# A change to a kernel

A Trainium2 kernel in Tile for eight cores. Each change is traced through the code before it is run; then its result is given, and at the end why.

## The inputs

From the reference program:

~~~python
D_MODEL = 2048
BATCH = 1
SEQ = 1024
DEPTH = 1
D_MIX = D_MODEL
D_HGRN = D_MIX // 2
D_GLA = D_MIX - D_HGRN
HGRN_DK = 128
HGRN_HEADS = D_HGRN // HGRN_DK
HGRN_DV = D_HGRN // HGRN_HEADS
GLA_HEADS = 4
GLA_DK_TOTAL = D_GLA // 2
GLA_DK = GLA_DK_TOTAL // GLA_HEADS
GLA_DV = D_GLA // GLA_HEADS
GLA_GATE_RANK = 16
GLA_GATE_TAU = 16.0
PLE_DIM = 256
CHUNK = 64
EPS = 1e-6
IN_SPLITS = [D_HGRN, D_HGRN, D_HGRN, D_HGRN,
             GLA_DK_TOTAL, GLA_DK_TOTAL, D_GLA, D_GLA,
             GLA_GATE_RANK]
D_IN = sum(IN_SPLITS)
kernel_name = "hgrn2_gla_parallel_heads_ple"
_drawn_inputs = setup_float32
def setup_float32(seed: int = 0) -> dict:
    key = jax.random.key(0)
    ks = jax.random.split(key, 16)
    f32 = jnp.float32
    nrm = lambda k, shape, s: (jax.random.normal(k, shape, f32) * s)
    gain = lambda k, shape: 1.0 + 0.02 * jax.random.normal(k, shape, f32)
    return {
        "x": jax.random.normal(ks[0], (BATCH, SEQ, D_MODEL), f32),
        "p": jax.random.normal(ks[1], (DEPTH, BATCH, SEQ, PLE_DIM), f32),
        "norm_mix_w": gain(ks[2], (DEPTH, D_MODEL)),
        "w_in": nrm(ks[3], (DEPTH, D_MODEL, D_IN), D_MODEL ** -0.5),
        "hgrn_lb": nrm(ks[4], (DEPTH + 1, D_HGRN), 0.1),
        "gla_gate_w2": nrm(ks[5], (DEPTH, GLA_GATE_RANK, GLA_DK_TOTAL), GLA_GATE_RANK ** -0.5),
        "gla_gate_b": nrm(ks[6], (DEPTH, GLA_DK_TOTAL), 0.01),
        "hgrn_norm_w": gain(ks[7], (DEPTH, D_HGRN)),
        "gla_norm_w": gain(ks[8], (DEPTH, D_GLA)),
        "w_out": nrm(ks[9], (DEPTH, D_MIX, D_MODEL), D_MIX ** -0.5),
        "ple_proj": nrm(ks[10], (DEPTH, PLE_DIM, D_MODEL), PLE_DIM ** -0.5),
        "ple_norm_w": gain(ks[11], (DEPTH, D_MODEL)),
        "ple_gate_norm_w": gain(ks[12], (DEPTH, D_MODEL)),
        "ple_gate_w": nrm(ks[13], (DEPTH, D_MODEL, D_MODEL), D_MODEL ** -0.5),
        "ple_gate_b": nrm(ks[14], (DEPTH, D_MODEL), 0.01),
        "final_norm_w": gain(ks[15], (D_MODEL,)),
    }
def setup_float32(seed=0):
    import zlib
    import numpy as np
    out = dict(_drawn_inputs(seed))
    spreads = {}
    factors = {'norm_mix_w': 3.28,
     'hgrn_lb': 8.0,
     'gla_gate_b': 30.002,
     'hgrn_norm_w': 86.989,
     'gla_norm_w': 91.462,
     'ple_norm_w': 200.0,
     'ple_gate_norm_w': 64.0,
     'ple_gate_b': 200.0,
     'final_norm_w': 20.712}
    for name, (base, spread) in spreads.items():
        noise = np.random.default_rng([zlib.crc32(name.encode()), seed]).standard_normal(out[name].shape)
        drawn = base * np.exp(spread * noise) if base else spread * noise
        out[name] = __import__('jax').numpy.asarray(drawn.astype(out[name].dtype))
    for name, factor in factors.items():
        out[name] = (out[name] * factor).astype(out[name].dtype)
    return out
def setup_inputs():
    return {k: jnp.asarray(v).astype(jnp.bfloat16) for k, v in setup_float32(0).items()}
~~~

## The kernel

This version passes the check below.

~~~python
import numpy as np
from concourse import bass, mybir
from concourse.libnrt import PhysicalAddress, get_dma_mask_from_physical, logical_to_physical_core_id
from concourse.kernels.custom_comms.operand import DstId, remote_transfer
BF = mybir.dt.bfloat16
F32 = mybir.dt.float32
U16 = mybir.dt.uint16
ACT = mybir.ActivationFunctionType
OP = mybir.AluOpType
AX = mybir.AxisListType
POOL = mybir.EngineType.Pool
SP = mybir.EngineType.SP
DVE = mybir.EngineType.DVE
PEE = mybir.EngineType.PE
RG = [list(range(8))]
D = 2048
KT = 16
EPS = 1e-6
SCALE = 128.0 ** -0.5
LEVELS = (2, 4, 8, 16, 32, 64)
T = 512
def input_shard_spec():
    return {}
def core_of(arm, r):
    pd = logical_to_physical_core_id(arm.logical - arm.logical % 8 + r, arm.node_id_4, trn_type="TRN2")
    return PhysicalAddress.from_phys(pd), get_dma_mask_from_physical(int(arm) % 128, pd)
def level_masks():
    j = np.arange(128)[:, None]
    i = np.arange(128)[None, :]
    ms = [((j // 2 == i // 2) & (j <= i))]
    for m in (2, 4, 8):
        ms.append((j // (2 * m) == i // (2 * m)) & (j % (2 * m) < m) & (i % (2 * m) >= m))
    return np.stack([m.astype(np.float32) for m in ms], 1)
def halves(t, m):
    v = t.rearrange("p (n two m) -> p n two m", two=2, m=m)
    return v[:, :, 0, :], v[:, :, 1, :]
def kernel(tc, ins, outs):
    nc = tc.nc
    V, S, G, PE = nc.vector, nc.scalar, nc.gpsimd, nc.tensor
    x, out, w_in = ins["x"][0], outs[0][0], ins["w_in"][0]
    pid = nc.partition_id()
    half = pid // 4
    hg = pid % 4
    with (
        tc.sbuf_pool(name="big", bufs=1) as big,
        tc.sbuf_pool(name="one", bufs=1) as one,
        tc.sbuf_pool(name="two", bufs=2) as two,
        tc.psum_pool(name="pacc", bufs=3) as pacc,
        tc.psum_pool(name="ptp", bufs=2) as ptp,
        tc.psum_pool(name="psc", bufs=3) as psc,
    ):
        def acc(shape=(128, 512), dt=F32):
            return pacc.tile(list(shape), dt, name="acc", tag="acc")
        def tps(shape, dt=BF):
            return ptp.tile(list(shape), dt, name="tp", tag="tp")
        def scb(shape=(128, 4, 128), dt=F32):
            return psc.tile(list(shape), dt, name="sc", tag="sc")
        WH, WG, GAT = 0, 32768, 32768 + 25088
        wh = big.tile([128, KT, 1024], BF, name="wh", offset=WH)
        wg = big.tile([128, KT, 784], BF, name="wg", offset=WG)
        xt = [big.tile([128, D], BF, name=f"xt{i}", offset=GAT + 4096 * i) for i in range(4)]
        xs = [big.tile([128, D], BF, name=f"xs{i}", offset=GAT + 16384 + 4096 * i) for i in range(2)]
        idf = big.tile([128, 128], F32, name="idf", offset=GAT + 24576)
        mkf = big.tile([128, 512], F32, name="mkf", offset=GAT + 25088)
        po = big.tile([128, 4, 256], BF, name="po", offset=GAT + 27136)
        scr = big.tile([128, D], BF, name="scr", offset=GAT + 29184)
        UT = GAT + 32896
        SL = UT + 16384
        uT = big.tile([128, KT, T], BF, name="uT", offset=UT)
        def wload(dst, col, n):
            nc.sync.dma_start(out=dst, in_=w_in[:, bass.ds(col, n)].rearrange("(k p) c -> p k c", p=128))
        def xload(i):
            nc.sync.dma_start(out=xt[i][:], in_=x[bass.ds(half * 512 + i * 128, 128), :])
        ident_d = nc.inline_tensor(np.eye(128, dtype=np.float32), name="ident_f32")
        masks_d = nc.inline_tensor(level_masks().reshape(128, 512), name="masks_f32")
        warm = one.tile([1, 8], F32, name="warm")
        V.memset(warm[:], 0.0)
        S.activation(out=warm[:], in_=warm[:], func=ACT.Silu)
        xload(0)
        nc.scalar.dma_start(out=idf[:], in_=ident_d[:, :])
        rows = one.tile([16, 2, 128], BF, name="rows")
        w2 = one.tile([16, 128], BF, name="w2")
        def row(i, n, ap):
            nc.sync.dma_start(out=rows[i:i + n, 1, :], in_=ap.rearrange("(a p) -> a p", p=128))
        nc.scalar.dma_start(out=rows[:, 0, :], in_=ins["norm_mix_w"][0].rearrange("(a p) -> a p", p=128))
        wload(wh[:, :, 0:256], hg * 256 + 2048, 256)
        xload(1)
        xload(2)
        xload(3)
        wload(wh[:, :, 512:768], hg * 256 + 1024, 256)
        wload(wh[:, :, 768:1024], hg * 256, 256)
        for a in range(2):
            row(4 + 2 * a, 2, ins["hgrn_lb"][a, bass.ds(hg * 256, 256)])
        row(8, 2, ins["hgrn_norm_w"][0, bass.ds(hg * 256, 256)])
        row(10, 2, ins["gla_norm_w"][0, bass.ds(hg * 256, 256)])
        row(12, 1, ins["gla_gate_b"][0, bass.ds(hg * 128, 128)])
        row(0, 4, ins["ple_gate_norm_w"][0, bass.ds(hg * 512, 512)])
        nc.sync.dma_start(out=w2[:], in_=ins["gla_gate_w2"][0, :, bass.ds(hg * 128, 128)])
        nc.sync.dma_start(out=mkf[:], in_=masks_d[:, :])
        wload(wg[:, :, 0:256], hg * 256 + 5120, 256)
        nc.sync.dma_start(out=wg[:, :, 256:272], in_=w_in[:, 7168:7184].rearrange("(k p) c -> p k c", p=128))
        wload(wg[:, :, 272:400], hg * 128 + 4608, 128)
        wload(wg[:, :, 400:528], hg * 128 + 4096, 128)
        wload(wh[:, :, 256:512], hg * 256 + 3072, 256)
        wload(wg[:, :, 528:784], hg * 256 + 6144, 256)
        nc.sync.dma_start(out=po[:], in_=ins["p"][0, 0, bass.ds(half * 512, 512), :].rearrange("(b p) c -> p b c", p=128))
        plw = one.tile([128, 2, 512], BF, name="plw")
        nc.sync.dma_start(out=plw[:], in_=ins["ple_proj"][0, :, bass.ds(hg * 512, 512)].rearrange("(k p) c -> p k c", p=128))
        pnw = one.tile([128, 512], BF, name="pnw")
        nc.sync.dma_start(out=pnw[:], in_=ins["ple_norm_w"][0:1, bass.ds(hg * 512, 512)].to_broadcast((128, 512)))
        mhalf = one.tile([128, 4], F32, name="mhalf")
        G.memset(mhalf[:], -0.5)
        def rsqrt_into(dst, src):
            G.tensor_tensor(out=dst, in0=src, in1=mhalf[:, 0:src.shape[1]], op=OP.pow)
        ident = one.tile([128, 128], BF, name="ident")
        V.tensor_copy(out=ident[:], in_=idf[:])
        prf = one.tile([128, 32], F32, name="prf")
        def params(i, n):
            prp = tps((128, 16))
            PE.transpose(prp[:, 0:n], rows[0:n, i, :], ident[0:n, 0:n])
            V.tensor_copy(out=prf[:, 16 * i:16 * i + n], in_=prp[:, 0:n])
        params(0, 16)
        nmw, pgw, gb1 = prf[:, 0:16], prf[:, 16:20], prf[:, 28:29]
        vH = one.tile([128, 4, 256], BF, name="vH")
        vG = one.tile([128, 4, 256], BF, name="vG")
        sz = one.tile([128, 4, 512], BF, name="sz")
        st = one.tile([128, 4, 4], F32, name="st")
        def token_proj(i, w, c, n):
            ps = acc((128, n))
            for k in range(KT):
                PE.matmul(ps[:], lhsT=uT[:, k, i * 128:(i + 1) * 128], rhs=w[:, k, c:c + n], start=(k == 0), stop=(k == KT - 1))
            return ps
        def make_u(i):
            s_ = st[:, i, :]
            S.activation(out=scr[:, 0:1024], in_=xt[i][:, 0:1024], func=ACT.Square, accum_out=s_[:, 0:1])
            if i == 0:
                V.scalar_tensor_tensor(out=scr[:, 1024:2048], in0=xt[i][:, 1024:2048], scalar=1.0, in1=xt[i][:, 1024:2048], op0=OP.mult, op1=OP.mult, accum_out=s_[:, 1:2])
            else:
                S.activation(out=scr[:, 1024:2048], in_=xt[i][:, 1024:2048], func=ACT.Square, accum_out=s_[:, 1:2])
            V.tensor_add(out=s_[:, 2:3], in0=s_[:, 0:1], in1=s_[:, 1:2])
            V.tensor_scalar(out=s_[:, 2:3], in0=s_[:, 2:3], scalar1=1.0 / D, scalar2=EPS, op0=OP.mult, op1=OP.add)
            rsqrt_into(s_[:, 3:4], s_[:, 2:3])
            V.tensor_scalar(out=xs[i % 2][:], in0=xt[i][:], scalar1=s_[:, 3:4], scalar2=None, op0=OP.mult)
            for q2 in range(2):
                tp = scb((128, 8, 128), BF)
                for a in range(8):
                    k = q2 * 8 + a
                    PE.transpose(tp[:, a, :], xs[i % 2][:, k * 128:(k + 1) * 128], ident[:])
                V.tensor_tensor(out=uT[:, q2 * 8:q2 * 8 + 8, i * 128:(i + 1) * 128], in0=tp[:], in1=nmw[:, q2 * 8:q2 * 8 + 8, None].to_broadcast((128, 8, 128)), op=OP.mult)
        with tc.manual_schedule(engines={DVE, POOL}):
            for i in range(4):
                make_u(i)
        for i in range(4):
            ps = token_proj(i, wh, 0, 256)
            S.copy(out=vH[:, i, :], in_=ps[:])
        params(1, 13)
        dl = one.tile([128, 2], F32, name="dl")
        V.tensor_sub(out=dl[:], in0=prf[:, 20:22], in1=prf[:, 22:24])
        lb = one.tile([128, 2], F32, name="lb")
        S.activation(out=lb[:], in_=dl[:], func=ACT.Tanh, scale=0.5)
        V.tensor_scalar(out=lb[:], in0=lb[:], scalar1=0.5, scalar2=0.5, op0=OP.mult, op1=OP.add)
        c0 = one.tile([128, 2], F32, name="c0")
        V.tensor_scalar(out=c0[:], in0=lb[:], scalar1=0.5, scalar2=0.5, op0=OP.mult, op1=OP.add)
        c1 = one.tile([128, 2], F32, name="c1")
        V.tensor_scalar(out=c1[:], in0=lb[:], scalar1=-0.5, scalar2=0.5, op0=OP.mult, op1=OP.add)
        c1n = one.tile([128, 2], F32, name="c1n")
        V.tensor_scalar(out=c1n[:], in0=lb[:], scalar1=0.5, scalar2=-0.5, op0=OP.mult, op1=OP.add)
        nws = one.tile([128, 4], F32, name="nws")
        V.tensor_scalar(out=nws[:, 0:2], in0=prf[:, 26:28], scalar1=SCALE, scalar2=None, op0=OP.mult)
        V.tensor_scalar(out=nws[:, 2:4], in0=prf[:, 24:26], scalar1=SCALE, scalar2=None, op0=OP.mult)
        mk = one.tile([128, 4, 128], U16, name="mk")
        G.tensor_copy(out=mk[:].rearrange("p a b -> p (a b)"), in_=mkf[:])
        Kz = [[one.tile([128, T], BF, name=f"kz{i}{j}") for j in range(2)] for i in range(2)]
        for a in Kz:
            for b in a:
                G.memset(b[:], 0.0)
        Ab = [one.tile([128, 4, 128], BF, name=f"Ab{i}") for i in range(3)]
        for a in Ab:
            G.memset(a[:], 0.0)
        Qi = [one.tile([128, T], BF, name=f"Qi{i}") for i in range(3)]
        Sl = big.tile([128, 4, 512], F32, name="Sl", offset=SL)
        Sb = one.tile([128, 3, 512], BF, name="Sb")
        Sf = [one.tile([128, 256], BF, name=f"Sf{i}") for i in range(2)]
        Sin = [one.tile([128, 256], BF, name=f"Sin{i}") for i in range(2)]
        for s_ in Sin:
            G.memset(s_[:], 0.0)
        Pc = one.tile([128, 3, 4], F32, name="Pc")
        OFF = (256, 384, 0)
        DV = (128, 128, 256)
        def t16(name, bufs=2):
            return two.tile([128, T], BF, name=name, tag=name, bufs=bufs)
        def t32(name, bufs=2):
            return two.tile([128, T], F32, name=name, tag=name, bufs=bufs)
        def feat_proj(w, c):
            ps = acc()
            for k in range(KT):
                PE.matmul(ps[:], lhsT=w[:, k, c:c + 128], rhs=uT[:, k, :], start=(k == 0), stop=(k == KT - 1))
            return ps
        def ladder(hd, q, k, F):
            kev, kod = Kz[hd % 2]
            R = t32("R")
            r = {}
            f0, f1 = halves(F[:], 1)
            r0, r1 = halves(R[:], 1)
            q0, q1 = halves(q[:], 1)
            k0, k1 = halves(k[:], 1)
            Q1 = t16("Q1")
            a0, a1 = halves(Q1[:], 1)
            G.memset(r1, 1.0)
            G.tensor_copy(out=halves(kev[:], 1)[0], in_=k0)
            G.tensor_copy(out=halves(kod[:], 1)[1], in_=k1)
            S.copy(out=a0, in_=q0)
            S.copy(out=r0, in_=f1)
            V.tensor_mul(out=a1, in0=q1, in1=f1)
            V.tensor_mul(out=f1, in0=f1, in1=f0)
            for m in LEVELS:
                X = t16(f"X{m}", 1 if m > 16 else 2)
                x0, x1 = halves(X[:], m)
                f0, f1 = halves(F[:], m)
                r0, r1 = halves(R[:], m)
                q0, q1 = halves(q[:], m)
                k0, k1 = halves(k[:], m)
                n = T // (2 * m)
                V.tensor_mul(out=x0, in0=k0, in1=r0)
                V.tensor_mul(out=x1, in0=q1, in1=f1)
                V.tensor_mul(out=r0, in0=r0, in1=f1[:, :, m - 1:m].to_broadcast((128, n, m)))
                V.tensor_mul(out=f1, in0=f1, in1=f0[:, :, m - 1:m].to_broadcast((128, n, m)))
                r[m] = X
            Ks = t16("Ks", 1)
            V.tensor_mul(out=Ks[:], in0=k[:], in1=R[:])
            V.tensor_mul(out=Qi[hd][:], in0=q[:], in1=F[:])
            V.tensor_copy(out=Pc[:, hd, 0:3], in_=F[:].rearrange("p (c t) -> p c t", t=128)[:, 0:3, 127])
            r.update(kev=kev, kod=kod, Q1=Q1, q=q, Ks=Ks, F=F)
            return r
        def state(hd, r):
            dv = DV[hd]
            v = (vH[:, :, 0:128], vH[:, :, 128:256], vG[:])[hd]
            o = OFF[hd]
            kp = tps((128, 4, 128))
            for c in range(4):
                PE.transpose(kp[:, c, :], r["Ks"][:, c * 128:(c + 1) * 128], ident[:])
            kT = two.tile([128, 4, 128], BF, name="kT", tag="kT", bufs=1)
            S.copy(out=kT[:], in_=kp[:])
            for c2 in range(0, 4, 512 // dv):
                sp = scb((128, 512 // dv, dv))
                for c in range(c2, c2 + 512 // dv):
                    PE.matmul(sp[:, c - c2, :], lhsT=kT[:, c, :], rhs=v[:, c, :], start=True, stop=True)
                for c in range(c2, c2 + 512 // dv):
                    if c == 0:
                        V.tensor_copy(out=Sl[:, 0, o:o + dv], in_=sp[:, 0, :])
                    else:
                        V.scalar_tensor_tensor(out=Sl[:, c, o:o + dv], in0=Sl[:, c - 1, o:o + dv], scalar=r["F"][:, c * 128 + 127:c * 128 + 128], in1=sp[:, c - c2, :], op0=OP.mult, op1=OP.add)
            S.copy(out=Sf[0][:, o - 256:o - 256 + dv] if hd < 2 else Sf[1][:], in_=Sl[:, 3, o:o + dv])
            for c in (1, 2):
                V.tensor_mul(out=Pc[:, hd, c:c + 1], in0=Pc[:, hd, c:c + 1], in1=Pc[:, hd, c - 1:c])
        def carry(hd):
            o, dv = OFF[hd], DV[hd]
            si = Sin[1][:] if hd == 2 else Sin[0][:, o - 256:o - 256 + dv]
            for c in range(3):
                V.scalar_tensor_tensor(out=Sb[:, c, o:o + dv], in0=si, scalar=Pc[:, hd, c:c + 1], in1=Sl[:, c, o:o + dv], op0=OP.mult, op1=OP.add)
        def scores(hd, r):
            A = Ab[hd]
            ch = [slice(c * 128, (c + 1) * 128) for c in range(4)]
            for i, m in enumerate((1, 2, 4, 8)):
                ps = scb()
                for c in range(4):
                    if m == 1:
                        PE.matmul(ps[:, c, :], lhsT=r["kev"][:, ch[c]], rhs=r["Q1"][:, ch[c]], start=True, stop=False)
                        PE.matmul(ps[:, c, :], lhsT=r["kod"][:, ch[c]], rhs=r["q"][:, ch[c]], start=False, stop=True)
                    else:
                        PE.matmul(ps[:, c, :], lhsT=r[m][:, ch[c]], rhs=r[m][:, ch[c]], start=True, stop=True)
                V.copy_predicated(out=A[:], mask=mk[:, i:i + 1, :].to_broadcast((128, 4, 128)), data=ps[:])
            for m in (16, 32, 64):
                ps = scb()
                for c in range(4):
                    PE.matmul(ps[:, c, :], lhsT=r[m][:, ch[c]], rhs=r[m][:, ch[c]], start=True, stop=True)
                for b in range(0, 128, 2 * m):
                    S.copy(out=A[b:b + m, :, b + m:b + 2 * m], in_=ps[b:b + m, :, b + m:b + 2 * m])
        raw, lad = {}, {}
        for hd in range(2):
            ps = feat_proj(wh, 512 + hd * 128)
            th = t32("R")
            S.activation(out=th[:], in_=ps[:], func=ACT.Tanh, scale=0.5)
            F = t32("F")
            V.tensor_scalar(out=F[:], in0=th[:], scalar1=c1[:, hd:hd + 1], scalar2=c0[:, hd:hd + 1], op0=OP.mult, op1=OP.add)
            k_ = t16("k")
            V.tensor_scalar(out=k_[:], in0=th[:], scalar1=c1n[:, hd:hd + 1], scalar2=c1[:, hd:hd + 1], op0=OP.mult, op1=OP.add)
            ps = feat_proj(wh, 768 + hd * 128)
            q_ = t16("q")
            S.activation(out=q_[:], in_=ps[:], func=ACT.Silu)
            raw[hd] = (q_, k_, F)
        lad[0] = ladder(0, *raw[0])
        glr = one.tile([128, 4, 16], BF, name="glr")
        for i in range(4):
            ps = token_proj(i, wg, 0, 272)
            S.copy(out=vG[:, i, :], in_=ps[:, 0:256])
            S.copy(out=glr[:, i, :], in_=ps[:, 256:272])
        glrT_p = tps((16, T))
        for i in range(4):
            PE.transpose(glrT_p[:, i * 128:(i + 1) * 128], glr[:, i, :], ident[:])
        glrT = one.tile([16, T], BF, name="glrT")
        S.copy(out=glrT[:], in_=glrT_p[:])
        Yb = [one.tile([128, 4, 512], BF, name=f"Yb{b}") for b in range(4)]
        Hb = [one.tile([128, 4, 516], U16, name=f"Hb{b}") for b in range(4)]
        Fs = [one.tile([128, 4, 2], U16, name=f"Fs{b}") for b in range(4)]
        gat = [big.tile([128, 8, 512], BF, name=f"gat{b}", offset=GAT + 8224 * b) for b in range(4)]
        lg = acc()
        PE.matmul(lg[:], lhsT=w2[:], rhs=glrT[:], start=True, stop=True)
        ab, mx, mn = [big.tile([128, T], F32, name=f"gt{i}", offset=GAT + 2048 * i) for i in range(3)]
        gb1n = one.tile([128, 1], F32, name="gb1n")
        V.tensor_scalar(out=gb1n[:], in0=gb1, scalar1=-1.0, scalar2=None, op0=OP.mult)
        S.activation(out=ab[:], in_=lg[:], func=ACT.Abs, bias=gb1)
        S.activation(out=mx[:], in_=lg[:], func=ACT.Relu, scale=-1.0, bias=gb1n[:])
        S.activation(out=ab[:], in_=ab[:], func=ACT.Exp, scale=-1.0)
        S.activation(out=ab[:], in_=ab[:], func=ACT.Ln, bias=1.0)
        G.tensor_tensor(out=mn[:], in0=mx[:], in1=ab[:], op=OP.add)
        gF = t32("F")
        S.activation(out=gF[:], in_=mn[:], func=ACT.Exp, scale=-1.0 / 16.0)
        pT_p = scb((128, 2, 512), BF)
        for a in range(2):
            for b in range(4):
                PE.transpose(pT_p[:, a, b * 128:(b + 1) * 128], po[:, b, a * 128:(a + 1) * 128], ident[:])
        pT = one.tile([128, 2, 512], BF, name="pT")
        S.copy(out=pT[:], in_=pT_p[:])
        with tc.collective(replica_groups=RG, shared_outs=[t[:] for t in (*Sin, *Yb, *Hb, *Fs, *gat)], sems=18) as cc:
            def send_state(i):
                for arm in tc.SwitchCoreId([POOL], n=512):
                    me = arm.logical % 8
                    if me < 4:
                        pa, m = core_of(arm, me + 4)
                        cc.remote_dma(Sin[i][:], Sf[i][:], remote_sem=cc.sems[i], pid=pa.pnc, routing_id=pa.rid, dma_engine_mask=m)
                    else:
                        cc.wait_entry_barrier(synchronizes=[])
                        cc.wait_inc(cc.sems[i], 8, acquire=[Sin[i][:]])
            def share(sem, src, dst):
                for arm in tc.SwitchCoreId([POOL], n=512):
                    me = arm.logical % 8
                    tr = []
                    for d in range(4):
                        pa, m = core_of(arm, me - me % 4 + d)
                        assert m == 0xFFFF
                        tr.append(remote_transfer(dst_ids=[DstId(rid=pa.rid, pnc=pa.pnc)], dma_engine_mask=0xF << (4 * d),
                                                  remote_sem=cc.sems[sem].sem, src=src[:], dst=dst[:, me % 4, :]))
                    cc.remote_dma_fused(tr)
                cc.wait_inc(cc.sems[sem], 16, acquire=[dst[:]])
            def z_proj(i, w, c, o):
                ps = token_proj(i, w, c, 256)
                S.activation(out=sz[:, i, o:o + 256], in_=ps[:], func=ACT.Silu)
            state(0, lad[0])
            scores(0, lad[0])
            lad[1] = ladder(1, *raw[1])
            ps_k = feat_proj(wg, 272)
            gk = t16("k")
            S.copy(out=gk[:], in_=ps_k[:])
            ps_q = feat_proj(wg, 400)
            gq = t16("q")
            S.copy(out=gq[:], in_=ps_q[:])
            state(1, lad[1])
            send_state(0)
            scores(1, lad[1])
            lad[2] = ladder(2, gq, gk, gF)
            for hd in range(2):
                carry(hd)
            for i in range(4):
                z_proj(i, wh, 256, 256)
            z_proj(0, wg, 528, 0)
            z_proj(1, wg, 528, 0)
            state(2, lad[2])
            send_state(1)
            scores(2, lad[2])
            z_proj(2, wg, 528, 0)
            z_proj(3, wg, 528, 0)
            carry(2)
            wo = big.tile([128, KT, 512], BF, name="wo", offset=WH)
            gw = big.tile([128, KT, 512], BF, name="gw", offset=WH + 16384)
            nc.sync.dma_start(out=wo[:], in_=ins["w_out"][0, :, bass.ds(hg * 512, 512)].rearrange("(k p) c -> p k c", p=128))
            nc.sync.dma_start(out=gw[:], in_=ins["ple_gate_w"][0, :, bass.ds(hg * 512, 512)].rearrange("(k p) c -> p k c", p=128))
            wg_at = [WG]
            ut_at = [UT]
            def late(at, shape, dt, name):
                n = int(np.prod(shape[1:])) * (4 if dt == F32 else 2)
                t = big.tile(list(shape), dt, name=name, offset=at[0])
                at[0] += (n + 31) // 32 * 32
                return t
            rot = {}
            def spin(name, dt=BF, n=512):
                if name not in rot:
                    rot[name] = [0, [late(wg_at, (128, n), dt, f"{name}{i}") for i in range(2)]]
                r_ = rot[name]
                r_[0] += 1
                return r_[1][r_[0] % 2]
            xq = late(wg_at, (128, 4, 512), BF, "xq")
            nc.sync.dma_start(out=xq[:], in_=x[bass.ds(half * 512, 512), bass.ds(hg * 512, 512)].rearrange("(b p) c -> p b c", p=128))
            gbb = late(ut_at, (128, 512), BF, "gbb")
            nc.sync.dma_start(out=gbb[:], in_=ins["ple_gate_b"][0:1, bass.ds(hg * 512, 512)].to_broadcast((128, 512)))
            fnw = late(ut_at, (128, 512), BF, "fnw")
            nc.sync.dma_start(out=fnw[:], in_=ins["final_norm_w"][bass.ds(hg * 512, 512)].rearrange("(a d) -> a d", a=1).to_broadcast((128, 512)))
            Hm = [late(ut_at, (128, 516), U16, f"Hm{b}") for b in range(4)]
            er = late(wg_at, (128, 4, 512), BF, "er")
            def e_batch(b):
                ps = acc()
                for a in range(2):
                    PE.matmul(ps[:], lhsT=pT[:, a, b * 128:(b + 1) * 128], rhs=plw[:, a, :], start=(a == 0), stop=(a == 1))
                sq = spin("sq")
                S.activation(out=sq[:], in_=ps[:], func=ACT.Square, accum_out=Hm[b][:, 514:516].bitcast(F32))
                V.tensor_mul(out=er[:, b, :], in0=ps[:], in1=pnw[:])
            def readout(b):
                o = scb((128, 512))
                bs = slice(b * 128, (b + 1) * 128)
                for n, hd in enumerate((2, 0, 1)):
                    os_ = slice(OFF[hd], OFF[hd] + DV[hd])
                    v = (vH[:, b, 0:128], vH[:, b, 128:256], vG[:, b, :])[hd]
                    if b == 0:
                        s_prev = Sin[1][:] if hd == 2 else Sin[0][:, OFF[hd] - 256:OFF[hd] - 256 + DV[hd]]
                    else:
                        s_prev = Sb[:, b - 1, os_]
                    PE.matmul(o[:, os_], lhsT=Ab[hd][:, b, :], rhs=v, start=(n == 0), stop=False, skip_group_check=True)
                    PE.matmul(o[:, os_], lhsT=Qi[hd][:, bs], rhs=s_prev, start=False, stop=True, skip_group_check=True)
                ss = two.tile([128, 4], F32, name="ss", tag="ss")
                sq = spin("sq")
                for hd in range(3):
                    os_ = slice(OFF[hd], OFF[hd] + DV[hd])
                    S.activation(out=sq[:, os_], in_=o[:, os_], func=ACT.Square, scale=SCALE / DV[hd] ** 0.5, accum_out=ss[:, hd:hd + 1])
                V.tensor_scalar(out=ss[:, 0:3], in0=ss[:, 0:3], scalar1=EPS, scalar2=None, op0=OP.add)
                rs = two.tile([128, 4], F32, name="rs", tag="rs")
                rsqrt_into(rs[:, 0:3], ss[:, 0:3])
                y = spin("y")
                for hd in range(3):
                    os_ = slice(OFF[hd], OFF[hd] + DV[hd])
                    V.scalar_tensor_tensor(out=y[:, os_], in0=o[:, os_], scalar=rs[:, hd:hd + 1], in1=sz[:, b, os_], op0=OP.mult, op1=OP.mult)
                tp = tps((128, 4, 128))
                for j in range(4):
                    PE.transpose(tp[:, j, :], y[:, j * 128:(j + 1) * 128], ident[:])
                ym = spin("ym")
                V.tensor_tensor(out=ym[:].rearrange("p (j t) -> p j t", j=4), in0=tp[:], in1=nws[:, :, None].to_broadcast((128, 4, 128)), op=OP.mult)
                share(2 + b, ym, Yb[b])
            readout(0)
            e_batch(0)
            e_batch(1)
            readout(1)
            e_batch(2)
            readout(2)
            e_batch(3)
            readout(3)
            hf = [big.tile([128, 512], F32, name=f"hf{b}", offset=SL + 2048 * b) for b in range(4)]
            def w_out(b):
                ps = acc()
                for s in range(4):
                    for j in range(4):
                        k = 8 + 2 * s + j if j < 2 else 2 * s + j - 2
                        PE.matmul(ps[:], lhsT=Yb[b][:, s, j * 128:(j + 1) * 128], rhs=wo[:, k, :], start=(s + j == 0), stop=(s + j == 6))
                V.tensor_add(out=hf[b][:], in0=ps[:], in1=xq[:, b, :])
            def share_h(b):
                hb = spin("hb")
                V.tensor_copy(out=hb[:], in_=hf[b][:])
                sq = spin("sq")
                S.activation(out=sq[:], in_=hf[b][:], func=ACT.Square, accum_out=Hm[b][:, 512:514].bitcast(F32))
                tp = tps((128, 4, 128))
                for j in range(4):
                    PE.transpose(tp[:, j, :], hb[:, j * 128:(j + 1) * 128], ident[:])
                V.tensor_tensor(out=Hm[b][:, 0:512].bitcast(BF).rearrange("p (j t) -> p j t", j=4), in0=tp[:], in1=pgw[:, :, None].to_broadcast((128, 4, 128)), op=OP.mult)
                share(6 + b, Hm[b], Hb[b])
            def gate(b):
                sm = two.tile([128, 4], F32, name="sm", tag="sm")
                sums = Hb[b][:].rearrange("p s f -> p (s f)").bitcast(F32).rearrange("p (s f) -> p f s", s=4)[:, 256:258, :]
                V.reduce_sum(out=sm[:, 0:2], in_=sums, axis=AX.X)
                V.tensor_scalar(out=sm[:, 0:2], in0=sm[:, 0:2], scalar1=1.0 / D, scalar2=EPS, op0=OP.mult, op1=OP.add)
                rsqrt_into(sm[:, 2:4], sm[:, 0:2])
                e2 = spin("e2")
                V.tensor_scalar(out=e2[:], in0=er[:, b, :], scalar1=sm[:, 3:4], scalar2=0.5, op0=OP.mult, op1=OP.mult)
                ps = acc()
                for s in range(4):
                    for j in range(4):
                        PE.matmul(ps[:], lhsT=Hb[b][:, s, j * 128:(j + 1) * 128].bitcast(BF), rhs=gw[:, 4 * s + j, :], start=(s + j == 0), stop=(s + j == 6))
                return sm, e2, ps
            def gate_out(b, sm, e2, ps):
                lgt = spin("lgt", F32)
                V.scalar_tensor_tensor(out=lgt[:], in0=ps[:], scalar=sm[:, 2:3], in1=gbb[:], op0=OP.mult, op1=OP.add)
                S.activation(out=lgt[:], in_=lgt[:], func=ACT.Tanh, scale=0.5)
                V.scalar_tensor_tensor(out=lgt[:], in0=lgt[:], scalar=1.0, in1=e2[:], op0=OP.add, op1=OP.mult)
                V.tensor_add(out=hf[b][:], in0=hf[b][:], in1=lgt[:])
                fm = two.tile([128, 2], U16, name="fm", tag="fm")
                sq = spin("sq")
                S.activation(out=sq[:], in_=hf[b][:], func=ACT.Square, accum_out=fm[:].bitcast(F32))
                share(10 + b, fm, Fs[b])
            def finish(b):
                fs = two.tile([128, 2], F32, name="fs", tag="fs")
                V.reduce_sum(out=fs[:, 0:1], in_=Fs[b][:].rearrange("p s f -> p (s f)").bitcast(F32), axis=AX.X)
                V.tensor_scalar(out=fs[:, 0:1], in0=fs[:, 0:1], scalar1=1.0 / D, scalar2=EPS, op0=OP.mult, op1=OP.add)
                rsqrt_into(fs[:, 1:2], fs[:, 0:1])
                om = spin("om")
                V.scalar_tensor_tensor(out=om[:], in0=hf[b][:], scalar=fs[:, 1:2], in1=fnw[:], op0=OP.mult, op1=OP.mult)
                for arm in tc.SwitchCoreId([POOL, SP], n=512):
                    me = arm.logical % 8
                    pa, m = core_of(arm, 0)
                    cc.remote_dma(gat[b][:, me, :], om[:], remote_sem=cc.sems[14 + b], pid=pa.pnc, routing_id=pa.rid, dma_engine_mask=m)
                    if me == 0:
                        cc.wait_inc(cc.sems[14 + b], 4 * 16 + 4 * 8, acquire=[gat[b][:]])
                        for q in range(2):
                            nc.sync.dma_start(out=out[512 * q + 128 * b:512 * q + 128 * b + 128, :].rearrange("p (r f) -> p r f", f=512), in_=gat[b][:, 4 * q:4 * q + 4, :])
            w_out(0)
            w_out(1)
            share_h(0)
            w_out(2)
            share_h(1)
            w_out(3)
            share_h(2)
            g = gate(0)
            share_h(3)
            for b in range(4):
                gate_out(b, *g)
                if b < 3:
                    g = gate(b + 1)
                finish(b)
~~~

## The check

Each version is built for the chip and then run in the instruction-level simulator with its race detector on. The run must end, and the outputs must be finite and agree with the reference within bounds. A version can fail by a data race, a semaphore race, a deadlock, NaN or inf, wrong values, a read of memory that it has not written, or a refusal by the build. The simulator fills memory that was never written with NaN and refuses most reads of bytes that still belong to an earlier tile. Tile gives a tile its slot at its first write; tiles of one tag take their slots in the order in which the code first writes them, while other ready work may be reordered; a deadlock over slots is found when the kernel is built.

## Change 1, to the kernel above

~~~diff
--- before.py
+++ after.py
@@ -63,8 +63,8 @@
         idf = big.tile([128, 128], F32, name="idf", offset=GAT + 24576)
         mkf = big.tile([128, 512], F32, name="mkf", offset=GAT + 25088)
         po = big.tile([128, 4, 256], BF, name="po", offset=GAT + 27136)
-        scr = big.tile([128, D], BF, name="scr", offset=GAT + 29184)
-        UT = GAT + 32896
+        scr = big.tile([128, 1024], BF, name="scr", offset=GAT + 29184)
+        UT = GAT + 32768
         SL = UT + 16384
         uT = big.tile([128, KT, T], BF, name="uT", offset=UT)
         def wload(dst, col, n):
@@ -132,11 +132,11 @@
             return ps
         def make_u(i):
             s_ = st[:, i, :]
-            S.activation(out=scr[:, 0:1024], in_=xt[i][:, 0:1024], func=ACT.Square, accum_out=s_[:, 0:1])
+            S.activation(out=scr[:], in_=xt[i][:, 0:1024], func=ACT.Square, accum_out=s_[:, 0:1])
             if i == 0:
-                V.scalar_tensor_tensor(out=scr[:, 1024:2048], in0=xt[i][:, 1024:2048], scalar=1.0, in1=xt[i][:, 1024:2048], op0=OP.mult, op1=OP.mult, accum_out=s_[:, 1:2])
+                V.scalar_tensor_tensor(out=xs[1][:, 0:1024], in0=xt[i][:, 1024:2048], scalar=1.0, in1=xt[i][:, 1024:2048], op0=OP.mult, op1=OP.mult, accum_out=s_[:, 1:2])
             else:
-                S.activation(out=scr[:, 1024:2048], in_=xt[i][:, 1024:2048], func=ACT.Square, accum_out=s_[:, 1:2])
+                S.activation(out=scr[:], in_=xt[i][:, 1024:2048], func=ACT.Square, accum_out=s_[:, 1:2])
             V.tensor_add(out=s_[:, 2:3], in0=s_[:, 0:1], in1=s_[:, 1:2])
             V.tensor_scalar(out=s_[:, 2:3], in0=s_[:, 2:3], scalar1=1.0 / D, scalar2=EPS, op0=OP.mult, op1=OP.add)
             rsqrt_into(s_[:, 3:4], s_[:, 2:3])
@@ -303,7 +303,7 @@
         Yb = [one.tile([128, 4, 512], BF, name=f"Yb{b}") for b in range(4)]
         Hb = [one.tile([128, 4, 516], U16, name=f"Hb{b}") for b in range(4)]
         Fs = [one.tile([128, 4, 2], U16, name=f"Fs{b}") for b in range(4)]
-        gat = [big.tile([128, 8, 512], BF, name=f"gat{b}", offset=GAT + 8224 * b) for b in range(4)]
+        gat = [big.tile([128, 8, 512], BF, name=f"gat{b}", offset=GAT + 8192 * b) for b in range(4)]
         lg = acc()
         PE.matmul(lg[:], lhsT=w2[:], rhs=glrT[:], start=True, stop=True)
         ab, mx, mn = [big.tile([128, T], F32, name=f"gt{i}", offset=GAT + 2048 * i) for i in range(3)]
~~~

### Trace

1. The diff, in its order.
 - `scr` shrinks from 2048 to 1024 bf16 columns. `UT` moves from GAT+32896 to GAT+32768, and `SL`, `uT`, `Sl`, `hf` and the `ut_at` tiles move with it.
 - In `make_u` the first Square writes all of `scr`. For `i == 0` the Vector square writes `xs[1][:, 0:1024]`. For the other trips the second Square writes `scr` again.
 - The `gat` stride goes from 8224 to 8192.
 - No semaphore, PSUM bank or pool tag changes.

2. Layout from GAT. `xt` takes 4·4096, 0 to 16384. `xs` takes 2·4096, to 24576. `idf` takes 512, to 25088. `mkf` takes 2048, to 27136. `po` takes 4·256·2 = 2048, to 29184. `scr` takes 1024·2 = 2048, to 31232. `UT` starts at 32768, so nothing meets `uT` and 1536 bytes are idle.

3. `gat[b]` holds 8·512·2 = 8192 bytes per partition. The four start at 0, 8192, 16384 and 24576, and the last ends at 32768, exactly at `UT`. Is a byte shared with `uT`, or with `gbb`, which is put at `UT` later? The ranges are half-open and touch without overlap. Two neighbouring `gat` tiles touch in the same way. GAT = 57856, so `UT` = 90624 = 32·2832, aligned for any dtype used.

4. Does the tighter stride bring a `gat` tile over a buffer still in use when remote data lands on core 0? `gat[0]` covers `xt0`, `xt1` and the three `gt` tiles (0 to 6144). `gat[1]` covers `xt2` and `xt3`, `gat[2]` covers `xs`, and `gat[3]` covers `idf`, `mkf`, `po` and `scr`. Their last readers are the `make_u` `V.tensor_scalar` and transposes, the `ident` copy, the `mk` copy, the `pT_p` transposes, the add into `mn` and the `gF` Exp. All of these are written before `with tc.collective(... shared_outs=[... *gat])`, which names the same tiles. The set of earlier tiles under `gat` is therefore finished by lines ahead of the collective.

5. `SL` = UT+16384 and `uT` is 16·512·2 = 16384 bytes, so `Sl` follows directly. `hf[3]` ends at SL+8192, the end of `Sl`. The `ut_at` tiles take 1024+1024+4·1056 = 6272, below 16384. Everything moved down by the same 128 bytes, so their mutual overlaps are unchanged, and the pool's top falls.

6. `make_u(0)`. ScalarE squares `xt[0][:, 0:1024]` into `scr[:]`, 1024 against 1024 columns. VectorE writes `xs[1][:, 0:1024]`, also 1024 against 1024, with its sum in `s_[:, 1:2]`. The operands are SBUF tensors as in the old line, and the bf16 junk output with an fp32 accumulator keeps its dtypes. Both inputs are the same slice, so they start in the same quadrant.

7. Is the junk in `xs[1]` ever used? Trip 0 then writes `xs[0]` through `xs[i % 2]` and transposes `xs[0]`. Trip 1 writes all 2048 columns of `xs[1]` by `V.tensor_scalar`, and only then do the transposes read it. Both writers are VectorE, `tc.manual_schedule(engines={DVE, POOL})` holds that engine to the written order, and the Trainium skill's PSUM page says VectorE's queue is strict FIFO. Tile also tracks write after write on the one tile. The data that reach TensorE are those of trip 1.

8. Trip 2 writes `xs[0]` after the transposes of trip 0, and trip 3 writes `xs[1]` after those of trip 1. Neither hazard is new. Could the early `xs[1]` write form a cycle? It waits only for `xt[0]`, since no earlier tile held those bytes.

9. `scr` in trips 1 to 3. Square of columns 0:1024 goes to `scr[:]`, then Square of 1024:2048 goes to `scr[:]`. Does the second destroy anything? No line reads `scr`; the sums leave through `s_[:, 0:1]` and `s_[:, 1:2]`, separate columns. Both writers are ScalarE on one tracked tile. In trip 0 ScalarE no longer shares `scr` with VectorE at all.

10. `s_[:, 2:3]` still adds the sums of the two halves, each over 1024 of the 2048 inputs, so the mean over D is unchanged.

11. In `finish`, the destination is `gat[b][:, me, :]`, the wait is 4·16+4·8 = 96, and the output DMAs read `gat[b][:, 4 * q:4 * q + 4, :]`. All are indexed by tile, so the new base moves sender and receiver together, every core building the same offsets.

12. Weighing: the riskiest new access is the Vector write of squares into `xs[1]`. It closes on the full rewrite by `V.tensor_scalar(out=xs[i % 2][:], ...)` in trip 1, ahead of any read. The closest space boundary, `gat[3]` against `uT`, is met exactly. A pass is forecast.

Verdict before the run: it passes the check (chance of passing: 95 in 100).

### Result

The version passed the check.

## Why change 1 passed

A near version deadlocked:

~~~text
concourse.bass_interp.DeadlockException: Deadlock detected!
Tile sm_8834 (needed by I-8835, InstTensorReduce from kernel.py::466) is waiting for a slot of tag 'sm' (without tag= or offset=, a tile's tag is its name) of pool 'two' (bufs=2); all of that tag's slots are held by sm_6512, sm_7580.
Tile gbb_2685 (needed by I-2686, InstDMACopy from kernel.py::395) is waiting for a slot of tag 'offset=90624 bytes=1024 bufs=1 align_bytes=32' of pool 'big' (bufs=1); live tiles on the bytes of that tag's free slots: gat3_627.
[cut]
~~~

From that version to this one:

~~~diff
--- before.py
+++ after.py
@@ -304,5 +304,5 @@
         Hb = [one.tile([128, 4, 516], U16, name=f"Hb{b}") for b in range(4)]
         Fs = [one.tile([128, 4, 2], U16, name=f"Fs{b}") for b in range(4)]
-        gat = [big.tile([128, 8, 512], BF, name=f"gat{b}", offset=GAT + 8224 * b) for b in range(4)]
+        gat = [big.tile([128, 8, 512], BF, name=f"gat{b}", offset=GAT + 8192 * b) for b in range(4)]
         lg = acc()
         PE.matmul(lg[:], lhsT=w2[:], rhs=glrT[:], start=True, stop=True)
~~~

The tightest place is the end of `gat[3]` against `UT`. With the stride of 8192 it takes 24576 to 32768 bytes past `GAT`, and `UT = GAT + 32768` begins where it ends: 57856 + 32768 = 90624.

The near version kept `8224 * b`, so `gat[3]` ran from 24672 to 32864, 96 bytes into that region. `gbb`, the first tile taken from `ut_at`, starts at 90624. The message says exactly this: `gbb_2685` waits at `offset=90624`, and the live tile on those bytes is `gat3_627`.

`gat[3]` is filled and drained only in `finish(3)`, which needs `gate_out`, which reads `gbb`. That closes the cycle. `gate_out(0)` cannot run, so the `sm` tiles of `gate(0)` and `gate(1)` keep both slots and that of `gate(2)` waits, which likely are `sm_6512`, `sm_7580` and `sm_8834`.

The kernel before the change had the stride 8224 too, but there `UT` was `GAT + 32896`, 32 bytes beyond 32864. The deciding rule, that a tile gets its bytes only once no live tile holds any of them, comes from the message. The `scr` and `xs[1]` edits are safe: `scr` is read nowhere, and trip 1 rewrites all of `xs[1]` before its transposes.

The trace in hindsight. The forecast was right. Step 3 decided it: 24576 + 8192 = 32768 equals `UT`, and it named `gbb`. It asked only about a shared byte, not the cycle that one would cause.

Step 1 is false in "No semaphore, PSUM bank or pool tag changes": the message shows that the tag of `gbb`, a tile with `offset=` and no `tag=`, contains the offset, so it now carries 90624 instead of 90752, and those of `gat[1]` to `gat[3]` change as well. This did not affect the forecast.

Step 7 took the effect of `tc.manual_schedule` from its name, a guess, but the tracked write after write on `xs[1]` closes the point. The result settles the doubt about the exact boundary; that the build's order is safe on a chip is not run.

To carry over. When a change moves a region's start in a pool of fixed offsets, add up the end of every tile laid below it, strides included. For any overlap, check whether the later tile is needed before the earlier one can be released.
